# A change to a kernel

A Trainium2 kernel in Tile for eight cores. Each change is traced through the code before it is run; then its result is given, and at the end why.

## The inputs

From the reference program:

~~~python
D_MODEL = 1024
BATCH = 1
SEQ = 2048
DEPTH = 2
CTX_LEN = 256
GRID_W = 64
HG_HEADS = 4
HG_DK = 64
HG_DV = 64
HG_W = HG_HEADS * HG_DV
MLA_HEADS = 4
MLA_NOPE = 128
MLA_ROPE = 64
MLA_DV = 128
MLA_Q_RANK = 256
MLA_KV_RANK = 128
MLA_QK = MLA_NOPE + MLA_ROPE
MLA_W = MLA_HEADS * MLA_DV
MLA_SCALE = MLA_QK ** -0.5
GLA_HEADS = 4
GLA_DK = 32
GLA_DV = 64
GLA_GATE_RANK = 16
GLA_TAU = 16.0
GLA_W = GLA_HEADS * GLA_DV
MIX_W = HG_W + MLA_W + GLA_W
CHUNK = 64
Q_BLOCK = 128
ROPE_BASE = 10000.0
ROPE_FREQS = MLA_ROPE // 4
NORM_EPS = 1e-6
FORGET_MIN = 1e-6
DEEPNORM_ALPHA = (2 * DEPTH) ** 0.25
DEEPNORM_BETA = (8 * DEPTH) ** -0.25
IN_SPLITS = (HG_HEADS * HG_DK, HG_HEADS * HG_DK, HG_HEADS * HG_DK, HG_W, HG_W,
             MLA_Q_RANK, MLA_KV_RANK, MLA_ROPE, MLA_W,
             GLA_HEADS * GLA_DK, GLA_HEADS * GLA_DK, GLA_W, GLA_GATE_RANK, GLA_GATE_RANK, GLA_W)
IN_W = sum(IN_SPLITS)
kernel_name = "hymba_hgrn2_mla_gla_prefix_trunk"
F32 = jnp.float32
def setup_float32(seed: int = 0) -> dict:
    key = jax.random.key(0)
    ks = jax.random.split(key, 19)
    def nrm(k, shape, s):
        return jax.random.normal(k, shape, F32) * s
    D = D_MODEL
    return {
        "x": nrm(ks[0], (BATCH, SEQ, D), 1.0),
        "c": nrm(ks[1], (BATCH, D), 1.0),
        "ctx": nrm(ks[2], (BATCH, CTX_LEN, D), 1.0),
        "c_ctx": nrm(ks[3], (D,), 1.0),
        "w_mod": nrm(ks[4], (DEPTH, D, 3 * D), 0.5 * D ** -0.5),
        "b_mod": nrm(ks[5], (DEPTH, 3 * D), 0.02),
        "w_in": nrm(ks[6], (DEPTH, D, IN_W), D ** -0.5),
        "w_out": nrm(ks[7], (DEPTH, MIX_W, D), DEEPNORM_BETA * MIX_W ** -0.5),
        "ln_g": 1.0 + nrm(ks[8], (DEPTH, D), 0.02),
        "ln_b": nrm(ks[9], (DEPTH, D), 0.02),
        "hg_lb_logits": nrm(ks[10], (DEPTH, 2, HG_HEADS * HG_DK), 0.5),
        "hg_norm_g": 1.0 + nrm(ks[11], (DEPTH, HG_DV), 0.02),
        "mla_q_norm_g": 1.0 + nrm(ks[12], (DEPTH, MLA_Q_RANK), 0.02),
        "mla_kv_norm_g": 1.0 + nrm(ks[13], (DEPTH, MLA_KV_RANK), 0.02),
        "mla_w_uq": nrm(ks[14], (DEPTH, MLA_Q_RANK, MLA_HEADS * MLA_QK), MLA_Q_RANK ** -0.5),
        "mla_w_ukv": nrm(ks[15], (DEPTH, MLA_KV_RANK, MLA_HEADS * (MLA_NOPE + MLA_DV)),
                          MLA_KV_RANK ** -0.5),
        "gla_w_a2": nrm(ks[16], (DEPTH, 2, GLA_GATE_RANK, GLA_HEADS * GLA_DK),
                         GLA_GATE_RANK ** -0.5),
        "gla_b_a": nrm(ks[17], (DEPTH, 2, GLA_HEADS * GLA_DK), 0.1),
        "gla_norm_g": 1.0 + nrm(ks[18], (DEPTH, GLA_DV), 0.02),
    }
def setup_float32(seed=0):
    import zlib
    import numpy as np
    out = dict(_drawn_inputs(seed))
    spreads = {}
    factors = {'ctx': 8.0,
     'c_ctx': 8.0,
     'b_mod': 8.0,
     'hg_lb_logits': 8.0,
     'hg_norm_g': 8.0,
     'mla_q_norm_g': 8.0,
     'mla_kv_norm_g': 8.0,
     'mla_w_uq': 8.0,
     'mla_w_ukv': 3.131,
     'gla_w_a2': 6.224,
     'gla_b_a': 8.0,
     'gla_norm_g': 8.0}
    for name, (base, spread) in spreads.items():
        noise = np.random.default_rng([zlib.crc32(name.encode()), seed]).standard_normal(out[name].shape)
        drawn = base * np.exp(spread * noise) if base else spread * noise
        out[name] = __import__('jax').numpy.asarray(drawn.astype(out[name].dtype))
    for name, factor in factors.items():
        out[name] = (out[name] * factor).astype(out[name].dtype)
    return out
def setup_inputs():
    return {k: jnp.asarray(v).astype(jnp.bfloat16) for k, v in setup_float32(0).items()}
~~~

## The kernel

This version passes the check below. Parts that the changes do not touch are left out, as marked.

~~~python
import numpy as np
import concourse.bass as bass
import concourse.tile as tile
from concourse import mybir
from concourse.kernels.custom_comms.mesh import tile_mesh_allgather_device
DBG = None
F32, F16, BF16 = mybir.dt.float32, mybir.dt.float16, mybir.dt.bfloat16
U8 = mybir.dt.uint8
ACT = mybir.ActivationFunctionType
ALU = mybir.AluOpType
AX = mybir.AxisListType
N, NL, NC = 288, 256, 32
ALPHA = 4.0 ** 0.25
EPS = 1e-6
LOG_FMIN = float(np.log(1e-6))
SC_Q = (192.0 ** -0.5) / 32.0
GROUPS = [list(range(8))]
C_HQ, C_HF, C_HI, C_HG, C_CQ, C_CKV, C_KR, C_MG, C_GQ, C_GK, C_GV, C_GA, C_GG = (
    0, 256, 768, 1024, 1280, 1536, 1664, 1728, 2240, 2368, 2496, 2752, 2784)
def input_shard_spec():
    ax = ("core_a", "core_b", "hbm")
    return {"x": (None, ax, None), "ctx": (None, ax, None), "w_mod": (None, None, ax), "b_mod": (None, ax)}
# ... lines 23 to 47 left out
def kernel(tc, ins, outs):
    nc = tc.nc
    V, S, G, PE = nc.vector, nc.scalar, nc.gpsimd, nc.tensor
# ... lines 51 to 59 left out
    with contextlib.ExitStack() as es:
        P1 = es.enter_context(tc.sbuf_pool(name="p1", bufs=1))
        PW = es.enter_context(tc.sbuf_pool(name="pw", bufs=2))
        PX = es.enter_context(tc.sbuf_pool(name="px", bufs=1))
        PC = es.enter_context(tc.sbuf_pool(name="pc", bufs=5))
        PK = es.enter_context(tc.sbuf_pool(name="pk", bufs=7))
        DR = es.enter_context(tc.tile_pool(name="dr", bufs=1, space=bass.MemoryType.DRAM))
        PS = es.enter_context(tc.psum_pool(name="ps", bufs=1))
        def t1(shape, dt, tag):
            return P1.tile(shape, dt, tag=tag, name=tag)
        def tw(shape, dt, tag):
            return PW.tile(shape, dt, tag=tag, name=tag)
        def wk(shape=(128, N), dt=F32):
            return PK.tile(list(shape), dt, tag="w", name="w")
        gcount = [0]
        def pg(dt=F32, cols=512):
            gcount[0] += 1
            return PS.tile([128, cols], dt, tag="g%d" % (gcount[0] % 3), name="g%d" % (gcount[0] % 3))
        acount = [0]
        def pa(dt=F32, cols=512):
            acount[0] += 1
            return PS.tile([128, cols], dt, tag="a%d" % (acount[0] % 2), name="a%d" % (acount[0] % 2))
        scount = [0]
        def psS():
            scount[0] += 1
            return PS.tile([128, 512], F32, tag="s%d" % (scount[0] % 3), name="s%d" % (scount[0] % 3))
        def mm(o, l, r, st, sp):
            PE.matmul(o, lhsT=l, rhs=r, start=st, stop=sp, skip_group_check=True)
        S.preload_act_table_set("natural_log_exp_and_others")
        id32 = t1([128, 128], F32, "id32")
# ... lines 90 to 98 left out
        def stage(name, ap, n):
            row[name] = off[0]
            nc.scalar.dma_start(out=stg[off[0]:off[0] + n, :], in_=ap)
            off[0] += n
# ... lines 103 to 120 left out
        def wchunk(l, c0, M, src="w_in"):
            t = PC.tile([128, 8, 288], BF16, tag="wch", name="wch")
            nc.sync.dma_start(out=t[:, :, 0:M], in_=ins[src][l, :, c0:c0 + M].rearrange("(k p) f -> p k f", p=128))
            return t
# ... lines 125 to 139 left out
        def ones(v, tag):
            t = t1([128, 128], F32, tag)
            V.memset(t[:], v)
            return t
# ... lines 144 to 156 left out
        def pc(name, i=0):
            return prm[:, row[name] + i:row[name] + i + 1]
# ... lines 159 to 183 left out
        for l in range(2):
            for j in range(3):
                o = pm[:, l * 6 + j * 2:l * 6 + j * 2 + 2]
                for k in range(8):
                    for hi, s_ in enumerate((sch, scl)):
                        mm(o, wm[:, l, k, j * 128:(j + 1) * 128],
                           s_[:].rearrange("p (c k) -> p k c", c=2)[:, k, :], k == 0 and hi == 0, k == 7 and hi == 1)
        mpay = t1([128, 6, 2], F32, "mpay")
        V.tensor_tensor(mpay[:], pm[:, 0:12].rearrange("p (a c) -> p a c", c=2),
# ... lines 193 to 210 left out
        V.memset(epst[:], EPS)
        def rsqrt(o, ps, newton=False):
            n = ps.shape[1]
            S.activation(o, ps, ACT.Ln, bias=epst[:])
            S.activation(o, o, ACT.Exp, scale=-0.5)
            if newton:
                t = wk()
                V.tensor_mul(t[:, :n], o, o)
                V.scalar_tensor_tensor(t[:, :n], ps, EPS, t[:, :n], ALU.add, ALU.mult)
                V.tensor_scalar(t[:, :n], t[:, :n], -0.5, 1.5, ALU.mult, ALU.add)
                V.tensor_mul(o, o, t[:, :n])
        def bc8(ap, n=8):
            return ap.unsqueeze(1).to_broadcast([128, n, ap.shape[1]])
        def layer_norm(src, dst):
# ... lines 225 to 235 left out
            rstd = wk()
            rsqrt(rstd[:], ps[:, :N], True)
            V.tensor_tensor(dst[:], dst[:], bc8(rstd[:]), ALU.mult)
        def softplus_neg(o, z):
            S.activation(o, z, ACT.Exp, scale=-1.0)
            G.tensor_scalar(o, o, 1e30, 1.0, ALU.min, ALU.add)
            S.activation(o, o, ACT.Ln)
        for l in range(2):
            L0 = l == 0
            xsp = DR.tile([128, 8 * N], F32, tag="xsp%d" % l, name="xsp%d" % l)
            nc.scalar.dma_start(out=xsp[:, :], in_=xT[:].rearrange("p a n -> p (a n)"))
# ... lines 247 to 256 left out
            dump("hh%d" % l, hh[:].rearrange("p a b -> p (a b)"))
            def proj(wt_, o_, M, two):
                ps = pg()
                for k in range(8):
                    lt = wt_[:, k, o_:o_ + M]
                    if two:
                        mm(ps[:M, :N], lt, hh[:, k, :], k == 0, False)
                        mm(ps[:M, :N], lt, hl[:, k, :], False, k == 7)
                    else:
                        mm(ps[:M, :N], lt, hh[:, k, :], k == 0, k == 7)
                return ps
            kpay = t1([128, 3, N], F16, "kpay")
            wc = wchunk(l, C_CKV, 192)
            wuq = t1([128, 2, 768], BF16, "wuq")
            wukv = t1([128, 1024], BF16, "wukv")
            nc.scalar.dma_start(out=wuq[:], in_=ins["mla_w_uq"][l].rearrange("(k p) f -> p k f", p=128))
            nc.scalar.dma_start(out=wukv[:], in_=ins["mla_w_ukv"][l])
            zk = proj(wc, 0, 128, True)
            zks = wk()
            V.tensor_copy(zks[:], zk[:, :N])
            sqk = wk()
            S.activation(sqk[:], zks[:], ACT.Square)
            pk = pg()
            mm(pk[:, :N], on128[:], sqk[:], True, True)
            rk = wk()
            rsqrt(rk[:], pk[:, :N], True)
            V.tensor_mul(zks[:], zks[:], rk[:])
            V.tensor_copy(kpay[:, 0, :], zks[:])
            V.tensor_sub(kpay[:, 1, :], zks[:], kpay[:, 0, :])
            wkr = t1([128, 8, 128], BF16, "wkr")
            sv = wc[:, :, 128:192]
            V.tensor_copy(wkr[:, :, 0:64], sv)
            for a in range(2):
                for b in range(2):
                    V.tensor_copy(wkr[:, :, 64 + a * 32 + b * 16:64 + a * 32 + b * 16 + 16],
                                  sv[:, :, a * 32 + (1 - b) * 16:a * 32 + (1 - b) * 16 + 16])
            def rope(ps, dst_hi, dst_lo, dup=None):
                ta = wk([64, N])
                tb = wk([64, N])
                V.tensor_mul(ta[:], ps[0:64, :N], cs[0:64, :])
                V.tensor_mul(tb[:], ps[64:128, :N], cs[64:128, :])
                V.tensor_add(ta[:], ta[:], tb[:])
                return ta
            zr = proj(wkr, 0, 128, True)
            kr = rope(zr, None, None)
            V.tensor_copy(kpay[0:64, 2, :], kr[:])
            V.tensor_sub(kpay[64:128, 2, :], kr[:], kpay[0:64, 2, :])
            kall = t1([128, 8, 3 * N], F16, "kall")
            tile_mesh_allgather_device(tc, kall[:], kpay[:].rearrange("p a n -> p (a n)"), "R p f -> S p R f", replica_groups=GROUPS, stream="k")
            dump("kpay%d" % l, kpay[:].rearrange("p a n -> p (a n)"))
            q3 = t1([128, 3, N], F16, "q3")
            k6 = t1([128, 6, N], F16, "k6")
            g6 = t1([128, 6, N], F32, "g6")
            def silu_to(o, ps, gain=None):
                e = wk()
                softplus_neg(e[:], ps[:, :N])
                S.activation(e[:], e[:], ACT.Exp, scale=-1.0)
                if gain is None:
                    V.tensor_mul(o, ps[:, :N], e[:])
                else:
                    V.scalar_tensor_tensor(o, ps[:, :N], gain, e[:], ALU.mult, ALU.mult)
            for d in range(2):
                wc = wchunk(l, C_HF + d * 256, 256)
                for p in range(2):
                    z = proj(wc, p * 128, 128, L0)
                    e = wk()
                    softplus_neg(e[:], z[:, :N])
                    gi = d * 3 + p
                    if L0:
                        V.tensor_scalar(g6[:, gi, :], e[:], -1.0, LOG_FMIN, ALU.mult, ALU.max)
                        S.activation(e[:], e[:], ACT.Exp, scale=-1.0)
                        V.tensor_scalar(k6[:, gi, :], e[:], -1.0, 1.0, ALU.mult, ALU.add)
                    else:
                        S.activation(e[:], e[:], ACT.Exp, scale=-1.0)
                        ci = d * 2 + p
                        V.tensor_scalar(k6[:, gi, :], e[:], noml[:, ci:ci + 1], oml[:, ci:ci + 1], ALU.mult, ALU.add)
                        V.tensor_scalar(e[:], e[:], oml[:, ci:ci + 1], lbt[:, ci:ci + 1], ALU.mult, ALU.add)
                        V.tensor_scalar(e[:], e[:], 1e-6, None, ALU.max)
                        S.activation(g6[:, gi, :], e[:], ACT.Ln)
            sg = t1([128, 4, N], F16, "sg")
            wc = wchunk(l, C_GA, 288)
            z = proj(wc, 0, 32, L0)
            gah = wk([32, N], F16)
            gal = wk([32, N], F16)
            S.copy(gah[:], z[0:32, :N])
            V.tensor_sub(gal[:], z[0:32, :N], gah[:])
            for d in range(2):
                u = pg()
                mm(u[:, :N], wa2[:, l, d, :], gah[:], True, False)
                mm(u[:, :N], wa2[:, l, d, :], gal[:], False, True)
                ba = pc("ba", l * 2 + d)
                au = wk()
                S.activation(au[:], u[:, :N], ACT.Abs, bias=ba)
                S.activation(au[:], au[:], ACT.Exp, scale=-1.0)
                S.activation(au[:], au[:], ACT.Ln, bias=1.0)
                gi = d * 3 + 2
                V.tensor_scalar(g6[:, gi, :], u[:, :N], ba, 0.0, ALU.add, ALU.min)
                V.tensor_sub(g6[:, gi, :], g6[:, gi, :], au[:])
                V.tensor_scalar(g6[:, gi, :], g6[:, gi, :], 1.0 / 16.0, -20.0, ALU.mult, ALU.max)
            for p in range(2):
                z = proj(wc, 32 + p * 128, 128, L0)
                silu_to(sg[:, 2 + p, :], z, pc("gn", l))
            wc = wchunk(l, C_GQ, 256)
            z = proj(wc, 128, 128, L0)
            S.copy(k6[:, 2, :], z[:, :N])
            S.copy(k6[:, 5, :], z[:, :N])
            z = proj(wc, 0, 128, L0)
            S.mul(q3[:, 2, :], z[:, :N], 32.0 ** -0.5)
            wc = wchunk(l, C_HQ, 256)
            for p in range(2):
                z = proj(wc, p * 128, 128, L0)
                silu_to(q3[:, p, :], z)
            v = t1([128, 3, 512], F16, "v")
            wvs = [wchunk(l, C_HI, 256), wchunk(l, C_GV, 256)]
            for t in range(3):
                M = 128 if t < 2 else 32
                ps = pg()
                for hf, (c0, o0) in enumerate(((C_HI, 0), (C_GV, 256))):
                    for k in range(8):
                        lo_ = hl[:, k, t * 128:t * 128 + M]
                        hi_ = hh[:, k, t * 128:t * 128 + M]
                        mm(ps[:M, o0:o0 + 256], hi_, wvs[hf][:, k, 0:256], k == 0, (k == 7) and not L0)
                        if L0:
                            mm(ps[:M, o0:o0 + 256], lo_, wvs[hf][:, k, 0:256], False, k == 7)
                S.copy(v[:M, t, :], ps[:M, :])
            wukT = t1([128, 4, 128], BF16, "wukT")
            pt = pg(BF16, 1024)
            for h in range(4):
                PE.transpose(pt[:, h * 128:(h + 1) * 128], wukv[:, h * 256:h * 256 + 128], idb[:])
            V.tensor_copy(wukT[:].rearrange("p h d -> p (h d)"), pt[:, 0:512])
            wqr = t1([128, 2, 4, 128], BF16, "wqr")
            for k in range(2):
                sv = wuq[:, k].rearrange("p (h e) -> p h e", h=4)[:, :, 128:192]
                V.tensor_copy(wqr[:, k, :, 0:64], sv)
                for a in range(2):
                    for b in range(2):
                        V.tensor_copy(wqr[:, k, :, 64 + a * 32 + b * 16:64 + a * 32 + b * 16 + 16],
                                      sv[:, :, a * 32 + (1 - b) * 16:a * 32 + (1 - b) * 16 + 16])
            wc = wchunk(l, C_CQ, 256)
            zq = [None, None]
            pq = pg()
            for j in range(2):
                z = proj(wc, j * 128, 128, True)
                zq[j] = wk()
                V.tensor_copy(zq[j][:], z[:, :N])
                sqq = wk()
                S.activation(sqq[:], zq[j][:], ACT.Square)
                mm(pq[:, :N], on256[:], sqq[:], j == 0, j == 1)
            rq = wk()
            rsqrt(rq[:], pq[:, :N])
            qn = t1([128, 2, 2, N], F16, "qn")
            for j in range(2):
                V.scalar_tensor_tensor(zq[j][:], zq[j][:], pc("qg", l * 2 + j), rq[:], ALU.mult, ALU.mult)
                V.tensor_scalar(zq[j][:], zq[j][:], SC_Q, None, ALU.mult)
                S.copy(qn[:, 0, j, :], zq[j][:])
                V.tensor_sub(qn[:, 1, j, :], zq[j][:], qn[:, 0, j, :])
            qa = t1([128, 2, 1152], F16, "qa")
            qr = t1([128, 2, 1152], F16, "qr")
            V.memset(qr[64:128, 1, :], 0.0)
            def put(dst, h, src, eng_copy):
                eng_copy(dst[:, h * 256:(h + 1) * 256], src[:, 0:NL])
                eng_copy(dst[:, 1024 + h * 32:1024 + (h + 1) * 32], src[:, NL:N])
            for h in range(4):
                ps = pg()
                for k in range(2):
                    for x_ in range(2):
                        mm(ps[:, :N], wuq[:, k, h * 192:h * 192 + 128], qn[:, x_, k, :], k == 0 and x_ == 0, k == 1 and x_ == 1)
                nh = wk([128, N], F16)
                nl = wk([128, N], F16)
                S.copy(nh[:], ps[:, :N])
                V.tensor_sub(nl[:], ps[:, :N], nh[:])
                ps = pg()
                mm(ps[:, :N], wukT[:, h, :], nh[:], True, False)
                mm(ps[:, :N], wukT[:, h, :], nl[:], False, True)
                qt = wk()
                V.tensor_scalar(qt[:], ps[:, :N], pc("kg", l), None, ALU.mult)
                put(qa[:, 0], h, qt, lambda o, i: S.copy(o, i))
                for (a, b, c_, d_) in ((h * 256, (h + 1) * 256, 0, NL), (1024 + h * 32, 1024 + (h + 1) * 32, NL, N)):
                    V.tensor_sub(qa[:, 1, a:b], qt[:, c_:d_], qa[:, 0, a:b])
                ps = pg()
                for k in range(2):
                    for x_ in range(2):
                        mm(ps[:, :N], wqr[:, k, h, :], qn[:, x_, k, :], k == 0 and x_ == 0, k == 1 and x_ == 1)
                qq = rope(ps, None, None)
                for (a, b, c_, d_) in ((h * 256, (h + 1) * 256, 0, NL), (1024 + h * 32, 1024 + (h + 1) * 32, NL, N)):
                    V.tensor_copy(qr[0:64, 0, a:b], qq[:, c_:d_])
                    V.tensor_copy(qr[64:128, 0, a:b], qq[:, c_:d_])
                    V.tensor_sub(qr[0:64, 1, a:b], qq[:, c_:d_], qr[0:64, 0, a:b])
            dump("qa%d" % l, qa[:].rearrange("p a n -> p (a n)"))
            wc = wchunk(l, C_HG, 256)
            for p in range(2):
                z = proj(wc, p * 128, 128, L0)
                silu_to(sg[:, p, :], z, pc("hn", l))
            mg = t1([128, 4, N], F32, "mg")
            for p2 in range(2):
                wc = wchunk(l, C_MG + p2 * 256, 256)
                for p in range(2):
                    z = proj(wc, p * 128, 128, L0)
                    silu_to(mg[:, p2 * 2 + p, :], z)
            pre = t1([128, 6, N], F32, "pre")
            msg = t1([128, 6, N], F32, "ex")
            G.memset(msg[:], 1.0)
            G.memset(msg[:, :, 0:1], 0.0)
            G.memset(msg[:, :, NL:NL + 1], 0.0)
            V.tensor_tensor_scan(pre[:].rearrange("p g n -> p (g n)"), msg[:].rearrange("p g n -> p (g n)"),
                                 g6[:].rearrange("p g n -> p (g n)"), 0.0, ALU.mult, ALU.add)
            tot = t1([128, 6, 2], F32, "tot")
            V.tensor_copy(tot[:, :, 0:1], pre[:, :, NL - 1:NL])
            V.tensor_copy(tot[:, :, 1:2], pre[:, :, N - 1:N])
            V.tensor_sub(pre[:, 3:6, :], g6[:, 3:6, :], pre[:, 3:6, :])
            cbw = pre[:, 3:6, :]
            dump("pre%d" % l, pre[:].rearrange("p a n -> p (a n)"))
            dump("k6%d" % l, k6[:].rearrange("p a n -> p (a n)"))
            dump("q3%d" % l, q3[:].rearrange("p a n -> p (a n)"))
            dump("v%d" % l, v[:, 0:2].rearrange("p a n -> p (a n)"))
            B = [pre[:, 0:3, :], cbw]
            kd = [k6[:, 0:3, :], k6[:, 3:6, :]]
            ed = t1([128, 6, N], F32, "ex")
            for (a, b) in ((0, NL), (NL, N)):
                V.tensor_tensor(ed[:, 0:3, a:b], pre[:, 0:3, b - 1:b].to_broadcast([128, 3, b - a]), pre[:, 0:3, a:b], ALU.subtract)
            V.tensor_scalar(ed[:, 3:6, :], cbw, -1.0, None, ALU.mult)
            S.activation(ed[:], ed[:], ACT.Exp)
            kdec = t1([128, 6, N], F16, "kqdec")
            V.tensor_mul(kdec[:], ed[:], k6[:])
            kdT = t1([128, 3, 768], F16, "kdT")
            for t in range(3):
                M = 128 if t < 2 else 32
                pt = pg(F16, 1024)
                for g in range(6):
                    PE.transpose(pt[:M, g * 128:(g + 1) * 128], kdec[:, g, t * 128:t * 128 + M], idh[:])
                S.copy(kdT[:M, t, :], pt[:M, 0:768])
            upay = t1([128, 396], mybir.dt.int32, "upay")
            ubt = upay[:, 384:396].bitcast(F32)
            us = upay[:, 0:384].bitcast(F16).rearrange("p (s g v) -> p s g v", s=2, g=6)
            for s in range(2):
                ph = pg()
                pl = pg()
                for d in range(2):
                    for g in range(3):
                        gi = d * 3 + g
                        for ti, t in enumerate((0, 1) if s == 0 else (2,)):
                            M = 128 if t < 2 else 32
                            st, sp = ti == 0, s == 1 or ti == 1
                            if g < 2:
                                mm(ph[:, (d * 2 + g) * 128:(d * 2 + g + 1) * 128], kdT[:M, t, gi * 128:(gi + 1) * 128], v[:M, t, g * 128:(g + 1) * 128], st, sp)
                            else:
                                mm(pl[:, d * 256:(d + 1) * 256], kdT[:M, t, gi * 128:(gi + 1) * 128], v[:M, t, 256:512], st, sp)
                for a in range(2):
                    for d in range(2):
                        V.tensor_copy(us[64 * a:64 * a + 64, s, d * 3:d * 3 + 2, :],
                                      ph[64 * a:64 * a + 64, :].rearrange("p (d g c) -> p d g c", d=2, g=2)[:, d, :, 64 * a:64 * a + 64])
                for a in range(4):
                    V.tensor_copy(us[32 * a:32 * a + 32, s, 2::3, :],
                                  pl[32 * a:32 * a + 32, :].rearrange("p (d c) -> p d c", d=2)[:, :, 64 * a:64 * a + 64])
                V.tensor_copy(ubt[:, s * 6:s * 6 + 6].unsqueeze(2), tot[:, :, s:s + 1])
            uall = t1([128, 8, 396], mybir.dt.int32, "uall")
            tile_mesh_allgather_device(tc, uall[:], upay[:], "R p f -> S p R f", replica_groups=GROUPS, stream="u")
# ... lines 514 to 528 left out
            HD = [(0, 2), (2, 4), (4, 8)]
            def halves(ap, h, n):
                vw = ap[:, :, 0:n].rearrange("p g (b w) -> p g b w", w=2 * h)
                return vw[:, :, :, 0:h], vw[:, :, :, h:2 * h]
# ... lines 533 to 536 left out
            for h in [128, 64, 32, 16, 8]:
# ... lines 538 to 552 left out
                for d in range(2):
                    q_ = PW.tile([128, 8, N], F16, tag="qb", name="qb")
                    k_ = PW.tile([128, 3, N], F16, tag="kb", name="kb")
# ... lines 556 to 570 left out
                    if h == 128:
                        for hf in range(2):
                            ps = pg()
                            for g in ((0, 1) if hf == 0 else (2,)):
                                e0, e1 = HD[g]
                                jc, ic = (0, 128) if d == 0 else (128, 0)
                                mm(ps[:, (e0 % 4) * 128:(e0 % 4) * 128 + (e1 - e0) * 128].rearrange("p (e n) -> p e n", n=128),
                                   k_[:, g, jc:jc + 128], q_[:, e0:e1, ic:ic + 128], True, True)
                            S.copy(s128[:, d, hf * 4:hf * 4 + 4, :], ps[:].rearrange("p (e n) -> p e n", n=128))
                if h in (64, 32):
                    for t in range(2):
                        ps = pg()
                        for d in range(2):
                            for b in range(64 // h):
                                for g in range(3):
# ... lines 586 to 589 left out
                                    mm(ps[r_:r_ + h, e0 * h:e1 * h].rearrange("p (e n) -> p e n", n=h),
                                       kb[d][:, g, c0 + jo:c0 + jo + h], qb[d][:, e0:e1, c0 + io:c0 + io + h], True, True)
                        for r_ in range(0, 128, h):
                            i0 = r_ ^ h
                            S.copy(sf[r_:r_ + h, t, :, i0:i0 + h], ps[r_:r_ + h, 0:8 * h].rearrange("p (e n) -> p e n", n=h))
                if h <= 16:
                    for part in range(2):
                        ps = pg()
                        for t in (range(2) if part == 0 else (0,)):
                            for qq_ in (range(4) if part == 0 else (0,)):
                                c0 = t * 128 + qq_ * 32 if part == 0 else NL
                                for d in range(2):
                                    for g in range(3):
# ... lines 603 to 605 left out
                                        io = h if d == 0 else 0
                                        mm(o[:, :, :, io:io + h], kb[d][:, g, c0:c0 + 32], i_[:, :, :, io:io + h], True, True)
                        w = 512 if part == 0 else 256
                        np_ = 128 if part == 0 else 32
# ... lines 610 to 617 left out
            for d in range(2):
# ... lines 619 to 626 left out
                for part in range(2):
# ... lines 628 to 630 left out
                    for t in (range(2) if part == 0 else (2,)):
                        qd = PW.tile([128, 8, 128], F32, tag="qb", name="qd")
# ... lines 633 to 637 left out
                        for qq_ in (range(4) if part == 0 else (0,)):
                            c0 = t * 128 + qq_ * 32
                            o0 = (t % 2) * 256
                            for g in range(3):
                                e0, e1 = HD[g]
                                mm(ps[32 * qq_:32 * qq_ + 32, o0 + e0 * 32:o0 + e1 * 32].rearrange("p (e i) -> p e i", i=32),
                                   kd8[:, g, c0:c0 + 32], qd[:, e0:e1, qq_ * 32:qq_ * 32 + 32], True, True)
                    mb = mk[:np_, d, :].unsqueeze(1).to_broadcast([np_, w // 32, 32])
                    v3 = lambda a: a[:np_, 0:w].rearrange("p (a b) -> p a b", b=32)
# ... lines 647 to 661 left out
            def rows(e):
                return (e // 2, 64 * (e % 2), 64) if e < 4 else (2, 32 * (e - 4), 32)
            ol = t1([128, 4, N], F32, "g6")
            for ft in range(4):
                ps = pg()
                for a in range(2):
# ... lines 668 to 670 left out
                    for t in range(2):
                        mm(o[:, t * 128:(t + 1) * 128], ve(t), sf[:, t, e, :], True, False)
                        mm(o[:, t * 128:(t + 1) * 128], ve(1 - t), s128[:, 1 - t, e, :], False, True)
                    mm(o[:, NL:N], ve(2, 0, 32), sfc[:, e, :], True, True)
                S.copy(ol[:, ft, :], ps[:, :N])
            dump("ol%d" % l, ol[:].rearrange("p a n -> p (a n)"))
# ... lines 677 to 679 left out
            V.tensor_mul(bm[:, :, 8:16], bv(0), mt[:, :, 8:16])
            V.tensor_mul(bm[:, :, 16:24], bv(1), mt[:, :, 16:24])
            inc = t1([128, 6, 24], F32, "inc")
            V.tensor_tensor_scan(inc[:].rearrange("p g n -> p (g n)"), msg24[:].rearrange("p g n -> p (g n)"),
                                 bm[:].rearrange("p g n -> p (g n)"), 0.0, ALU.mult, ALU.add)
            wt = t1([128, 6, 24], F32, "wt")
            for s in range(3):
                c0 = 8 * s
                V.tensor_tensor(wt[:, 0:3, c0:c0 + 8], inc[:, 0:3, c0 + 7:c0 + 8].to_broadcast([128, 3, 8]), inc[:, 0:3, c0:c0 + 8], ALU.subtract)
            V.tensor_sub(wt[:, 3:6, :], inc[:, 3:6, :], bm[:, 3:6, :])
            V.tensor_tensor(wt[:, :, 0:8], wt[:, :, 0:8], inc[:, :, 15:16].to_broadcast([128, 6, 8]), ALU.add)
            S.activation(wt[:], wt[:], ACT.Exp)
            V.tensor_mul(wt[:], wt[:], mt[:])
            sin = t1([128, 2, 384], F16, "sin")
            acct = t1([128, 3, 384], F32, "ex")
            acc, tmp = acct[:, 0:2], acct[:, 2]
            for s, lst in ((0, [(1, r, r) for r in range(8)] + [(0, r, 8 + r) for r in range(8)]), (1, [(1, r, 16 + r) for r in range(8)])):
                if s == 1 and not L0:
                    continue
                for n_, (sg_, r, wi_) in enumerate(lst):
                    src = uall[:, r, sg_ * 192:(sg_ + 1) * 192].bitcast(F16).rearrange("p (g v) -> p g v", g=6)
                    wv = wt[:, :, wi_:wi_ + 1].to_broadcast([128, 6, 64])
                    dst = acc[:, s] if n_ == 0 else tmp
                    V.tensor_tensor(dst.rearrange("p (g v) -> p g v", g=6), src, wv, ALU.mult)
                    if n_:
                        V.tensor_add(acc[:, s], acc[:, s], tmp)
                V.tensor_copy(sin[:, s, :], acc[:, s])
            yh = t1([128, 8, N], F16, "yh")
            yl = t1([128, 8, N], F16, "hl")
            def put_y(i, src, n0, n1):
                S.copy(yh[:, i, n0:n1], src)
                if L0:
                    V.tensor_sub(yl[:, i, n0:n1], src, yh[:, i, n0:n1])
            for ft in range(4):
                ps = pg()
                for a in range(2):
                    e = ft * 2 + a
                    g, r_, K = rows(e)
                    for s, (n0, n1) in enumerate(((0, NL), (NL, N))):
                        if s == 1 and not L0:
                            continue
                        for d in range(2):
                            gi = d * 3 + g
                            mm(ps[64 * a:64 * a + 64, n0:n1], sin[r_:r_ + K, s, gi * 64:(gi + 1) * 64], qdec[r_:r_ + K, gi, n0:n1], d == 0, d == 1)
                ne = N if L0 else NL
                V.tensor_add(ol[:, ft, :ne], ol[:, ft, :ne], ps[:, :ne])
                osq = wk()
                S.activation(osq[:, :ne], ol[:, ft, :ne], ACT.Square)
                pn = pg()
                mm(pn[:, :ne], onblk[:], osq[:, :ne], True, True)
                ro = wk()
                rsqrt(ro[:, :ne], pn[:, :ne])
                V.tensor_mul(ol[:, ft, :ne], ol[:, ft, :ne], ro[:, :ne])
                V.tensor_mul(ol[:, ft, :ne], ol[:, ft, :ne], sg[:, ft, :ne])
                put_y(ft if ft < 2 else ft + 4, ol[:, ft, :ne], 0, ne)
            dump("yrec%d" % l, yh[:, 0:2, 0:NL])
            vt = t1([128, 18, 2, 128], F16, "slotA")
            for kt in range(18):
                pt = pa(F16, 1024)
                for x_ in range(2 if L0 else 1):
                    if kt < 16:
                        src = kall[:, kt // 2, x_ * N + (kt % 2) * 128:x_ * N + (kt % 2) * 128 + 128]
                    else:
                        a = 4 * (kt - 16)
                        src = kall[:, a:a + 4, x_ * N + NL:x_ * N + N]
                        if True:
                            kc = tw([128, 4, 32], F16, "kc")
                            V.tensor_copy(kc[:], src)
                            src = kc[:].rearrange("p a b -> p (a b)")
                    PE.transpose(pt[:, x_ * 128:(x_ + 1) * 128], src, idh[:])
                w = 256 if L0 else 128
                S.copy(vt[:, kt].rearrange("p x d -> p (x d)")[:, 0:w], pt[:, 0:w])
            def keys(c, x_):
                if c < 4:
                    return kall[:, 2 * c:2 * c + 2, x_ * N:x_ * N + NL], 512
                return kall[:, :, x_ * N + NL:x_ * N + N], 256
            units = [(h, t) for h in range(4) for t in range(2)] + ([(4, 0)] if L0 else [])
            for (h, t) in units:
                q0 = h * 256 + t * 128
                chunks = range(5) if h < 4 else [4]
                cs_ = slice(0, 5) if h < 4 else slice(4, 5)
                nk = len(chunks)
                nm = tw([128, 8], F32, "nm")
                lsum = tw([128, 8], F32, "lsum")
                pr = PX.tile([128, 2304], F16, tag="pr", name="pr")
                for c in chunks:
                    ps = psS()
                    passes = [(qa[:, 0], 0), (qa[:, 1], 0), (qa[:, 0], 1), (qr[:, 0], 2), (qr[:, 1], 2)]
                    for i_, (qs, x_) in enumerate(passes):
                        rh, w = keys(c, x_)
                        o = ps[:, :w].rearrange("p (a b) -> p a b", a=rh.shape[1])
                        mm(o, qs[:, q0:q0 + 128], rh, i_ == 0, i_ == 4)
                    V.tensor_reduce(nm[:, c:c + 1], ps[:, :w], AX.X, ALU.max)
                    V.tensor_scalar(nm[:, c:c + 1], nm[:, c:c + 1], -32.0, None, ALU.mult)
                    S.activation(pr[:, c * 512:c * 512 + w], ps[:, :w], ACT.Exp, bias=nm[:, c:c + 1], scale=32.0, accum_out=lsum[:, c:c + 1])
                mn = tw([128, 1], F32, "mn")
                V.tensor_reduce(mn[:], nm[:, cs_], AX.X, ALU.min)
                wc_ = tw([128, 8], F32, "wcs")
                S.activation(wc_[:, cs_], nm[:, cs_], ACT.Exp, bias=mn[:], scale=-1.0)
                V.tensor_mul(lsum[:, cs_], lsum[:, cs_], wc_[:, cs_])
                rl = tw([128, 1], F32, "rl")
                V.tensor_reduce(rl[:], lsum[:, cs_], AX.X, ALU.add)
                V.reciprocal(rl[:], rl[:])
                V.tensor_scalar(wc_[:, cs_], wc_[:, cs_], rl[:], None, ALU.mult)
                dg = tw([128, 5, 128], F16, "dg")
                G.tensor_tensor(dg[:, cs_, :], idh[:].unsqueeze(1).to_broadcast([128, nk, 128]),
                                wc_[:, cs_].unsqueeze(2).to_broadcast([128, nk, 128]), ALU.mult)
                ptT = PX.tile([128, 18, 128], F16, tag="ptT", name="ptT")
                kts = list(range(18)) if h < 4 else [16, 17]
                for b0 in range(0, len(kts), 4):
                    pt = pa()
                    ks_ = kts[b0:b0 + 4]
                    for i_, kt in enumerate(ks_):
                        mm(pt[:, i_ * 128:(i_ + 1) * 128], pr[:, kt * 128:(kt + 1) * 128], dg[:, kt // 4, :], True, True)
                    S.copy(ptT[:, ks_[0]:ks_[0] + len(ks_), :],
                           pt[:, 0:128 * len(ks_)].rearrange("p (a b) -> p a b", b=128))
                po = pa()
                first = True
                for kt in kts:
                    for x_ in range(2 if L0 else 1):
                        mm(po[:, :128], vt[:, kt, x_, :], ptT[:, kt, :], first, kt == kts[-1] and (x_ == 1 or not L0))
                        first = False
                oh = tw([128, 128], F16, "oh")
                olo = tw([128, 128], F16, "olo")
                S.activation(oh[:], po[:, :128], ACT.Copy, scale=kg16[:, l:l + 1])
                if L0:
                    V.scalar_tensor_tensor(olo[:], po[:, :128], kg16[:, l:l + 1], oh[:], ALU.mult, ALU.subtract)
                pv = pa()
                for hh_ in ([h] if h < 4 else range(4)):
                    a, b = (0, 128) if h < 4 else (hh_ * 32, hh_ * 32 + 32)
                    n0, n1 = (t * 128, t * 128 + 128) if h < 4 else (NL, N)
                    wv_ = wukv[:, hh_ * 256 + 128:hh_ * 256 + 256]
                    mm(pv[:, a:b], wv_, oh[:, a:b], True, not L0)
                    if L0:
                        mm(pv[:, a:b], wv_, olo[:, a:b], False, True)
                yt = tw([128, 128], F32, "yt")
                for hh_ in ([h] if h < 4 else range(4)):
                    a, b = (0, 128) if h < 4 else (hh_ * 32, hh_ * 32 + 32)
                    n0, n1 = (t * 128, t * 128 + 128) if h < 4 else (NL, N)
                    V.scalar_tensor_tensor(yt[:, a:b], pv[:, a:b], 16.0, mg[:, hh_, n0:n1], ALU.mult, ALU.mult)
                    put_y(2 + hh_, yt[:, a:b], n0, n1)
            dump("ymla%d" % l, yh[:, 2:6, 0:NL])
            ne = N if L0 else NL
            xrl = t1([128, 8, N], F32, "slotB")
            nc.scalar.dma_start(out=xrl[:].rearrange("p a n -> p (a n)"), in_=xsp[:, :])
            rr = t1([128, 8, N], F32, "slotA")
            if not L0:
                V.memset(rr[:, :, NL:N], 0.0)
            for b in range(8):
                if b % 2 == 0:
                    wc = wchunk(l, b * 128, 256, "w_out")
                ps = pg()
                for k in range(8):
                    mm(ps[:, :ne], wc[:, k, (b % 2) * 128:(b % 2) * 128 + 128], yh[:, k, :ne], k == 0, k == 7 and not L0)
                    if L0:
                        mm(ps[:, :ne], wc[:, k, (b % 2) * 128:(b % 2) * 128 + 128], yl[:, k, :ne], False, k == 7)
                for c, (n0, n1) in enumerate(((0, NL), (NL, N))):
                    if c == 1 and not L0:
                        continue
                    V.tensor_scalar(rr[:, b, n0:n1], ps[:, n0:n1], mod[:, l, c, 16 + b:17 + b], None, ALU.mult)
                V.scalar_tensor_tensor(rr[:, b, :ne], xrl[:, b, :ne], ALPHA, rr[:, b, :ne], ALU.mult, ALU.add)
            layer_norm(rr, rr)
            xT = rr
            for b in range(8):
                V.tensor_scalar(xT[:, b, :], rr[:, b, :], pc("lg", l * 8 + b), pc("lb", l * 8 + b), ALU.mult, ALU.add)
            dump("xT%d" % l, xT[:].rearrange("p a n -> p (a n)"))
        fin = t1([128, 2, 1024], BF16, "g6")
        for t in range(2):
            for bh in range(2):
                ps = pg()
                for b in range(4):
                    PE.transpose(ps[:, b * 128:(b + 1) * 128], xT[:, bh * 4 + b, t * 128:(t + 1) * 128], id32[:])
                V.tensor_copy(fin[:, t, bh * 512:(bh + 1) * 512], ps[:])
                fall = t1([128, 8, 512], BF16, "kall" if bh else "slotB")
                tile_mesh_allgather_device(tc, fall[:], fin[:, t, bh * 512:(bh + 1) * 512], "R p f -> S p R f",
                                           replica_groups=GROUPS, stream="o")
                for q in range(2):
                    (nc.sync if q else nc.scalar).dma_start(
                        out=out[0, :, :].rearrange("(r t p) d -> t p r d", t=2, p=128)[t, :, 4 * q:4 * q + 4, bh * 512:(bh + 1) * 512],
                        in_=fall[:, 4 * q:4 * q + 4, :])
~~~

## The check

Each version is built for the chip and then run in the instruction-level simulator with its race detector on. The run must end, and the outputs must be finite and agree with the reference within bounds. A version can fail by a data race, a semaphore race, a deadlock, NaN or inf, wrong values, a read of memory that it has not written, or a refusal by the build. The simulator fills memory that was never written with NaN and refuses most reads of bytes that still belong to an earlier tile. Tile gives a tile its slot at its first write; tiles of one tag take their slots in the order in which the code first writes them, while other ready work may be reordered; a deadlock over slots is found when the kernel is built.

## Change 1, to the kernel above

~~~diff
--- before.py
+++ after.py
@@ -318,7 +318,7 @@
             for d in range(2):
                 wc = wchunk(l, C_HF + d * 256, 256)
                 for p in range(2):
-                    z = proj(wc, p * 128, 128, L0)
+                    z = proj(wc, p * 128, 128, False)
                     e = wk()
                     softplus_neg(e[:], z[:, :N])
                     gi = d * 3 + p
@@ -335,7 +335,7 @@
                         S.activation(g6[:, gi, :], e[:], ACT.Ln)
             sg = t1([128, 4, N], F16, "sg")
             wc = wchunk(l, C_GA, 288)
-            z = proj(wc, 0, 32, L0)
+            z = proj(wc, 0, 32, False)
             gah = wk([32, N], F16)
             gal = wk([32, N], F16)
             S.copy(gah[:], z[0:32, :N])
@@ -354,17 +354,17 @@
                 V.tensor_sub(g6[:, gi, :], g6[:, gi, :], au[:])
                 V.tensor_scalar(g6[:, gi, :], g6[:, gi, :], 1.0 / 16.0, -20.0, ALU.mult, ALU.max)
             for p in range(2):
-                z = proj(wc, 32 + p * 128, 128, L0)
+                z = proj(wc, 32 + p * 128, 128, False)
                 silu_to(sg[:, 2 + p, :], z, pc("gn", l))
             wc = wchunk(l, C_GQ, 256)
-            z = proj(wc, 128, 128, L0)
+            z = proj(wc, 128, 128, False)
             S.copy(k6[:, 2, :], z[:, :N])
             S.copy(k6[:, 5, :], z[:, :N])
-            z = proj(wc, 0, 128, L0)
+            z = proj(wc, 0, 128, False)
             S.mul(q3[:, 2, :], z[:, :N], 32.0 ** -0.5)
             wc = wchunk(l, C_HQ, 256)
             for p in range(2):
-                z = proj(wc, p * 128, 128, L0)
+                z = proj(wc, p * 128, 128, False)
                 silu_to(q3[:, p, :], z)
             v = t1([128, 3, 512], F16, "v")
             wvs = [wchunk(l, C_HI, 256), wchunk(l, C_GV, 256)]
@@ -375,8 +375,8 @@
                     for k in range(8):
                         lo_ = hl[:, k, t * 128:t * 128 + M]
                         hi_ = hh[:, k, t * 128:t * 128 + M]
-                        mm(ps[:M, o0:o0 + 256], hi_, wvs[hf][:, k, 0:256], k == 0, (k == 7) and not L0)
-                        if L0:
+                        mm(ps[:M, o0:o0 + 256], hi_, wvs[hf][:, k, 0:256], k == 0, (k == 7))
+                        if False:
                             mm(ps[:M, o0:o0 + 256], lo_, wvs[hf][:, k, 0:256], False, k == 7)
                 S.copy(v[:M, t, :], ps[:M, :])
             wukT = t1([128, 4, 128], BF16, "wukT")
@@ -445,13 +445,13 @@
             dump("qa%d" % l, qa[:].rearrange("p a n -> p (a n)"))
             wc = wchunk(l, C_HG, 256)
             for p in range(2):
-                z = proj(wc, p * 128, 128, L0)
+                z = proj(wc, p * 128, 128, False)
                 silu_to(sg[:, p, :], z, pc("hn", l))
             mg = t1([128, 4, N], F32, "mg")
             for p2 in range(2):
                 wc = wchunk(l, C_MG + p2 * 256, 256)
                 for p in range(2):
-                    z = proj(wc, p * 128, 128, L0)
+                    z = proj(wc, p * 128, 128, False)
                     silu_to(mg[:, p2 * 2 + p, :], z)
             pre = t1([128, 6, N], F32, "pre")
             msg = t1([128, 6, N], F32, "ex")
@@ -736,7 +736,7 @@
             vt = t1([128, 18, 2, 128], F16, "slotA")
             for kt in range(18):
                 pt = pa(F16, 1024)
-                for x_ in range(2 if L0 else 1):
+                for x_ in range(1):
                     if kt < 16:
                         src = kall[:, kt // 2, x_ * N + (kt % 2) * 128:x_ * N + (kt % 2) * 128 + 128]
                     else:
@@ -796,8 +796,8 @@
                 po = pa()
                 first = True
                 for kt in kts:
-                    for x_ in range(2 if L0 else 1):
-                        mm(po[:, :128], vt[:, kt, x_, :], ptT[:, kt, :], first, kt == kts[-1] and (x_ == 1 or not L0))
+                    for x_ in range(1):
+                        mm(po[:, :128], vt[:, kt, x_, :], ptT[:, kt, :], first, kt == kts[-1] and True)
                         first = False
                 oh = tw([128, 128], F16, "oh")
                 olo = tw([128, 128], F16, "olo")
~~~

### Trace

1. The hunks, in order.
 - Hunk 1 (`C_HF`): `proj` gets `two=False`, so layer 0 drops the eight `hl` matmuls. The destination is a `pg` bank.
 - Hunk 2 (`C_GA`, 32 columns): the same.
 - Hunk 3 (`C_GA` gates, `C_GQ`, `C_HQ`): the same, five call sites.
 - Hunk 4 (`v`): the `hl` matmuls are dropped and `stop` becomes `k == 7`.
 - Hunk 5 (`C_HG`, `C_MG`): as hunk 1.
 - Hunk 6 (`vt` build): one transpose per `kt` instead of two in layer 0. It touches the `pa` tile `pt` (F16, 1024 columns, tag `a0` or `a1`), `kall`, `kc` and `vt`.
 - Hunk 7 (`po`): one matmul per `kt`, with `vt[:, kt, 0, :]`. It touches a `pa` tile.
 No semaphore, pool tag or tile shape changes.

2. `proj` with `two=False`. The branch is `mm(ps[:M, :N], lt, hh[:, k, :], k == 0, k == 7)`. Trip k=0 starts the group, k=3 has neither flag, and k=7 stops it. Columns 0:288 of partitions 0:M are written. Readers use `z[:, :N]` with M=128, or `z[0:32, :N]` with M=32. Every byte read is written. Layer 1 takes this branch already, with the same extents. Hunks 1, 2, 3 and 5 are sound in coverage.

3. Hunk 4: is the group well formed? With t=0, M=128, hf=0, k=0 starts columns 0:256; hf=1, k=0 starts columns 256:512 of the same bank. The second start clears the bank's bits, as the Trainium skill's PSUM page states. The first group has already run its k=7 by then, because matmuls complete in program order, so no partial sum is left to add to. For t=2, M=32, the copy reads `ps[:32, :]`, all written. `lo_` is now only an unused slice. This closes.

4. Does `hl` lose its reader? No: `proj(..., True)` remains for `C_CKV`, `wkr` and `C_CQ`, so `hl` is still read. The later tile `yl` under tag `hl` is still written through `put_y` and read in the output projection in layer 0. The last `hl` reader moves earlier, which only lets the slot go sooner. This closes.

5. Hunk 6, layer 0, traced by hand. `pt = pa(F16, 1024)` makes a new tile in `a0` or `a1`.
 - kt=0: x_=0 only. `src = kall[:, 0, 0:128]`, and `PE.transpose(pt[:, 0:128], src, idh[:])` writes F16 columns 0:128, which are bytes 0 to 255 per partition.
 - kt=7: `src = kall[:, 3, 128:256]`; the same destination columns 0:128.
 - kt=17: a=4, `kc` is filled from `kall[:, 4:8, 256:288]`; the same destination columns 0:128.
 Nothing writes columns 128:256 of any of the 18 tiles.

6. Who reads those columns? The lines after the transpose are outside the hunk's change and still say `w = 256 if L0 else 128` and `S.copy(vt[:, kt].rearrange("p x d -> p (x d)")[:, 0:w], pt[:, 0:w])`. In layer 0, `w` is 256. So the ScalarE copy reads `pt[:, 0:256]`, bytes 0 to 511 per partition, while only bytes 0 to 255 were written into this tile. The old code filled the other half with `x_ = 1` at `pt[:, 128:256]`; that trip is gone.

7. Could something else have put data there? The tile is new at each `pa()` call, so its written part is what its own transposes wrote. An earlier tile of the same tag could have left bytes in the bank, but they belong to that earlier tile, and the simulator refuses such a read. If no earlier tile wrote them, the bytes are the NaN fill of never-written memory. The printed code has no earlier `pa()` call in layer 0; whether a left-out range has one does not change the finding, since either case is an illegal read. A transpose of 2-byte elements writes pairs inside its own 128 columns, an even count, so it does not spill into 128:256.

8. Does the first pass through the loop really run it? For l=0, `L0` is True, and kt=0 is reached once `kall` arrives. No condition on data guards the copy. It occurs on every schedule and on every core, and all 18 trips repeat it. In layer 1, `w` is 128 and the copy matches.

9. Is the harm confined? The copy lands in `vt[:, kt, 1, :]`. Hunk 7 reads only `vt[:, kt, 0, :]`, so the bad half does not reach `po`. The output values alone would not show it. But the check counts the read itself, not only what follows from it. If the NaN fill is what lies there, the cause is still the unwritten read.

10. Hunk 7: for h=0, kts 0 to 17, the first matmul starts, middle ones add, and kt=17 stops; for unit (4, 0), kts are 16 and 17. `po[:, :128]` is wholly written before `S.activation(oh[:], po[:, :128], ...)`. The group is sound. `olo` still comes from `po`.

11. Values. Layer 0 loses the fp16 remainder of the input (about 2e-4 relative) in gates, q, k and v of the recurrences, plus the low half of the MLA values. Layer 1's attention logits are large, since the gains are multiplied by 8, 8 and 3.131, so a small change in its input can move near-tied softmax rows. Whether that exceeds the bounds cannot be settled from the printed lines; `layer_norm` and `hh`'s preparation are partly left out. It would be met only at the final comparison, after step 6.

12. Weighing. The certain fault, on every schedule, is the layer 0 `S.copy` of `pt[:, 0:256]` where only `pt[:, 0:128]` has been written. A possible loss of accuracy ranks below it and comes later. The forecast is a read of unwritten or foreign PSUM bytes at the first `vt` copy, kt=0 in layer 0.

Verdict before the run: it reads memory that it has not written, or goes out of bounds (chance of passing: 5 in 100).

### Result

The version read memory that it had not written, or went out of bounds.

~~~text
concourse.bass_interp.WorkerFailure: Worker process crashed during simulation: 2 (exit code 1), 3 (exit code 1), 4 (exit code 1), 5 (exit code 1), 6 (exit code 1), 8 (exit code 1)
Worker 2 raised RuntimeError: Attempt to read data for psum tensor a1_1795 (id: 89) accessed memory that's partially uninitialized
(The other workers' errors are in this exception's `raised`, and on stderr.)
~~~

## Trying a fix

Step 6 of the trace found this fault. The message's psum tensor a1_1795 carries tag a1, the tag pa() gives its first tile since acount starts at 0; its uninitialized part fits columns 128:256, which the layer 0 copy still reads through w = 256. The copy's width must match the one transpose.

~~~diff
--- before.py
+++ after.py
@@ -748,5 +748,5 @@
                             src = kc[:].rearrange("p a b -> p (a b)")
                     PE.transpose(pt[:, x_ * 128:(x_ + 1) * 128], src, idh[:])
-                w = 256 if L0 else 128
+                w = 128
                 S.copy(vt[:, kt].rearrange("p x d -> p (x d)")[:, 0:w], pt[:, 0:w])
             def keys(c, x_):
~~~

With w at 128 the copy reads exactly the 128 columns that the transpose wrote, and hunk 7 reads only that half of vt, so no unwritten byte is used. No count, slot or tile shape changes. The risk is the values: layer 0 loses the low half of its input in the gates, the recurrences and the attention values, and layer 1 has large logits. That error was hidden by the crash and may exceed the bounds. Chance of passing: 66 in 100.

The patched version passed the check.

The run confirms that the narrower copy clears the refused read and that the outputs stay within the bounds in this check; the patched version was not run on a chip. It cures the fault: the copy now reads only what the transpose wrote. It gives up no part of the change and adds no order. The hunks ran only together, so none is proven alone. No other printed copy has the same slip.

## Why change 1 failed

The rule comes from the check: a copy out of PSUM that reads memory that the version has not written fails, even if nothing uses the value.

Before the change, the `x_` = 1 transpose of layer 0 filled columns 128:256 of each tile, so the copy's width matched.

By the code, only the checker objects: on a chip the copy would carry stale PSUM words into a half of `vt` that nothing reads (not run).

The trace in hindsight. Step 6 decided it, with the columns counted in step 5. Step 1 miscounts hunk 3: four `proj` call sites change there, not five. Step 11 miscounts with "multiplied by 8, 8 and 3.131": the inputs on the logit path carry three factors of 8 (`mla_q_norm_g`, `mla_kv_norm_g`, `mla_w_uq`) besides 3.131. Its "about 2e-4 relative" rests on the left-out preparation of `hh`. Step 7 left open whether the bytes were foreign or unwritten; the message says uninitialized. The accuracy doubt of step 11 is settled for this check: the patched version also leaves out all those terms and passes.

To carry over. When a loop that fills parts of a PSUM tile is shortened, compare the width of the copy that evacuates the tile with the columns still written, even if later code ignores the surplus.
